# A change to a kernel

A Trainium2 kernel in Tile. Each change is traced through the code before it is run; then its result is given, and at the end why.

## The inputs

From the reference program:

~~~python
D_MODEL = 1024
BATCH = 1
SEQ = 512
DEPTH = 1
GRID_W = 64
CTX_LEN = 256
HEAD_DIM = 64
ATTN_Q_HEADS = 8
ATTN_KV_HEADS = 2
ATTN_GROUP = ATTN_Q_HEADS // ATTN_KV_HEADS
WINDOW = 128
ATTN_BLOCK = 128
ROPE_BASE = 10000.0
DN_HEADS = 8
DN_HEAD_DIM = 64
CONV_W = 3
CHUNK = 64
N_DIR = 2
D_FF = 4 * D_MODEL
EPS = 1e-6
NEG_INF = -1e30
ATTN_WIDTH = ATTN_Q_HEADS * HEAD_DIM
KV_WIDTH = ATTN_KV_HEADS * HEAD_DIM
DN_WIDTH = DN_HEADS * DN_HEAD_DIM
IN_SPLITS = (ATTN_WIDTH, KV_WIDTH, KV_WIDTH, DN_WIDTH, DN_WIDTH, DN_WIDTH, DN_WIDTH,
             N_DIR * DN_HEADS, N_DIR * DN_HEADS, D_MODEL, D_MODEL)
IN_WIDTH = 4 * DN_WIDTH + ATTN_WIDTH + 2 * KV_WIDTH + 2 * N_DIR * DN_HEADS + 2 * D_MODEL
kernel_name = "hybrid_swa_gdn_dit_layer"
_drawn_inputs = setup_inputs
def setup_inputs(seed: int = 0) -> dict:
    key = jax.random.key(seed)
    ks = jax.random.split(key, 24)
    f32 = jnp.float32
    nrm = lambda k, shape, s: jax.random.normal(k, shape, f32) * s
    dt = jnp.exp(jax.random.uniform(ks[12], (DEPTH, N_DIR, DN_HEADS), f32, np.log(1e-3), np.log(1e-1)))
    return {
        "x": nrm(ks[0], (BATCH, SEQ, D_MODEL), 1.0),
        "c": nrm(ks[1], (BATCH, D_MODEL), 1.0),
        "ctx": nrm(ks[2], (BATCH, CTX_LEN, D_MODEL), 1.0),
        "c_ctx": nrm(ks[3], (D_MODEL,), 1.0),
        "w_ada": nrm(ks[4], (DEPTH, D_MODEL, 6 * D_MODEL), 0.5 * D_MODEL ** -0.5),
        "b_ada": nrm(ks[5], (DEPTH, 6 * D_MODEL), 0.02),
        "g_norm1": 1.0 + nrm(ks[6], (DEPTH, D_MODEL), 0.1),
        "w_in": nrm(ks[7], (DEPTH, D_MODEL, IN_WIDTH), D_MODEL ** -0.5),
        "q_norm_g": 1.0 + nrm(ks[8], (DEPTH, HEAD_DIM), 0.1),
        "k_norm_g": 1.0 + nrm(ks[9], (DEPTH, HEAD_DIM), 0.1),
        "attn_sink": nrm(ks[10], (DEPTH, ATTN_Q_HEADS), 0.5),
        "conv_w": nrm(ks[11], (DEPTH, CONV_W, 3 * DN_WIDTH), CONV_W ** -0.5),
        "a_log": jnp.log(jax.random.uniform(ks[13], (DEPTH, N_DIR, DN_HEADS), f32, 1.0, 16.0)),
        "dt_bias": dt + jnp.log(-jnp.expm1(-dt)),
        "dn_norm_g": 1.0 + nrm(ks[14], (DEPTH, DN_HEAD_DIM), 0.1),
        "w_br_attn": nrm(ks[15], (DEPTH, ATTN_WIDTH, D_MODEL), ATTN_WIDTH ** -0.5),
        "w_br_dn": nrm(ks[16], (DEPTH, DN_WIDTH, D_MODEL), DN_WIDTH ** -0.5),
        "w_out": nrm(ks[17], (DEPTH, D_MODEL, D_MODEL), D_MODEL ** -0.5),
        "g_norm2": 1.0 + nrm(ks[18], (DEPTH, D_MODEL), 0.1),
        "w_mlp1": nrm(ks[19], (DEPTH, D_MODEL, D_FF), D_MODEL ** -0.5),
        "w_mlp2": nrm(ks[20], (DEPTH, D_FF, D_MODEL), D_FF ** -0.5),
    }
def setup_inputs(seed=0):
    import zlib
    import numpy as np
    out = dict(_drawn_inputs(seed))
    spreads = {}
    factors = {'ctx': 3.959,
     'g_norm1': 2.722,
     'q_norm_g': 8.0,
     'k_norm_g': 8.0,
     'attn_sink': 8.0,
     'dn_norm_g': 5.387}
    for name, (base, spread) in spreads.items():
        noise = np.random.default_rng([zlib.crc32(name.encode()), seed]).standard_normal(out[name].shape)
        drawn = base * np.exp(spread * noise) if base else spread * noise
        out[name] = __import__('jax').numpy.asarray(drawn.astype(out[name].dtype))
    for name, factor in factors.items():
        out[name] = (out[name] * factor).astype(out[name].dtype)
    return out
~~~

## The kernel

This version passes the check below. Parts that the changes do not touch are left out, as marked.

~~~python
import numpy as np
from contextlib import ExitStack
import concourse.bass as bass
import concourse.tile as tile
from concourse import mybir
from concourse._compat import with_exitstack
F32 = mybir.dt.float32
F32R = mybir.dt.float32r
BF16 = mybir.dt.bfloat16
AF = mybir.ActivationFunctionType
ALU = mybir.AluOpType
AX = mybir.AxisListType
PSUM = bass.MemoryType.PSUM
NU = 167
NWR, NWS = 4, 2
FILL = 144, 36, 36, (8, 7, 3)
INV = 2, 12, 18, 0
QTS = 7, 5, 4, 7, 3, 6, 10, 7
CO = 1
LEAD = 1
ATT = 32
NHALF = 3
CTXAT = 3
CTXS = {3: (), 4: (0,), 5: (1, 2, 3), 6: (4, 5), 7: (6, 7)}
WARM = 3, 3
NONES = 16
AHEAD = 2
LATE = 12
HPAUSE = 2
FPAUSE, CPAUSE = 12, 16
NPL = ()
WEARLY = 0
ND1 = 3
NGD = 5
P = 128
D = 1024
KT = D // P
SEQ = 512
CTX = 256
TOK = SEQ + CTX
HD = 64
NH = 8
CH = 64
HC = CH // 2
NCC = CTX // CH
NCL = SEQ // CH
NC_ = NCC + NCL
WINDOW = 128
EPS = 1e-6
NEG = -1e30
SET_L, SET_E, SET_S = "natural_log_exp_and_others", "exp_and_others", "silu_and_others"
TABLES = {AF.Ln: [SET_L], AF.Exp: [SET_L, SET_E], AF.Tanh: [SET_E, SET_S], AF.Silu: [SET_S]}
T_AK, T_AV, T_AQ = 0, 1, 2
T_DK, T_DV, T_DQ, T_DZ = 6, 10, 14, 18
T_GA, T_GD = 22, 30
N_IN = 38
class Buf:
    def __init__(self, arena, start, n, ap):
        self.arena, self.start, self.n, self.ap = arena, start, n, ap
    def __getitem__(self, k):
        return self.ap[k]
    def free(self):
        for i in range(self.start, self.start + self.n):
            assert self.arena.used[i]
            self.arena.used[i] = False
class Arena:
    def __init__(self, at, unit, n):
        self.at, self.unit, self.used, self.ptr = at, unit, [False] * n, 0
    def get(self, cols, keep=False):
        n, tot = -(-cols // self.unit), len(self.used)
        order = range(tot - n, -1, -1) if keep else [(self.ptr + i) % tot for i in range(tot)]
        for s in order:
            if s + n <= tot and not any(self.used[s:s + n]):
                break
        else:
            raise MemoryError(f"{cols} columns, {self.used.count(False)} units free")
        self.used[s:s + n] = [True] * n
        if not keep:
            self.ptr = (s + n) % tot
        return Buf(self, s, n, self.at(s * self.unit, cols))
@with_exitstack
def tile_layer(ctx: ExitStack, tc: tile.TileContext, I: dict, out: bass.AP, dbg=None):
    nc = tc.nc
    V, A, G, PE = nc.vector, nc.scalar, nc.gpsimd, nc.tensor
    base = -(-nc._sbuf_addr_for_side("left") // 32) * 32
    nc.alloc_sbuf_tensor("arena", [P, NU * 256], F32, side="left")
    const = ctx.enter_context(tc.tile_pool(name="const", bufs=1))
    sb = ctx.enter_context(tc.tile_pool(name="sb", bufs=1))
    ps = ctx.enter_context(tc.tile_pool(name="ps", bufs=1, space=PSUM))
    uid = [0]
    def nm(s):
        uid[0] += 1
        return f"{s}_{uid[0]}"
    mem = Arena(lambda o, n: nc.alloc_sbuf_tensor_at(nm("m"), [P, n], F32, offset=base + o * 4).ap(), 256, NU)
    psum = ps.tile([P, 8 * 512], F32, name="banks")
    banks = Arena(lambda o, n: psum[:, o:o + n], 512, 8)
    def small(shape, name, dt=F32, bufs=4, tag=None):
        return sb.tile(shape, dt, tag=tag or name, bufs=bufs, name=nm(name))
    alloc, bank = mem.get, lambda n=1: banks.get(n * 512)
    def cload(key, shape, dt=F32):
        t = const.tile(list(shape), F32, name=f"c_{key}")
        nc.sync.dma_start(out=t, in_=I[key])
        return t
    def dump(key, ap):
        if dbg is not None and key in dbg:
            nc.sync.dma_start(out=dbg[key], in_=ap)
    r32 = lambda ap: ap.bitcast(F32R)
    f32_ = lambda ap: ap.bitcast(F32)
    bc = lambda ap, n: ap.unsqueeze(2).broadcast_to([ap.shape[0], ap.shape[1], n])
    nosync = mybir.DependencyInfo(mybir.DependencyClass.NoSync, mybir.DependencyReason.DATA)
    actg = {"set": None, "head": None, "ops": []}
    def act(out_, in_, func, **kw):
        sets = TABLES.get(func)
        if sets and actg["set"] not in sets:
            head = A.preload_act_table_set(sets[0])
            for o in actg["ops"]:
                tc.add_manual_dep(head.ins, o.name, nosync, reason="table sets")
            actg.update(set=sets[0], head=head.ins, ops=[head.ins])
        r = A.activation(out_, in_, func, **kw)
        if sets:
            tc.add_manual_dep(r.ins, actg["head"].name, nosync, reason="table sets")
            actg["ops"].append(r.ins)
        return r
    cc = cload("cc", [P, KT, 2])
    prm = cload("prm", [P, 188])
    ones = const.tile([P, P], F32, name="ones")
    V.memset(ones, 1.0)
    epsc = const.tile([P, 1], F32, name="epsc")
    V.memset(epsc, EPS)
    epsc4 = const.tile([P, 1], F32, name="epsc4")
    V.memset(epsc4, 4 * EPS)
    onec = const.tile([P, 1], F32, name="onec")
# ... lines 133 to 138 left out
    qgs = const.tile([P, 1], F32, name="qgs")
# ... lines 140 to 147 left out
    nsink = const.tile([P, 8], F32, name="nsink")
    V.tensor_scalar(nsink, sink, -1.0, None, op0=ALU.mult)
    def split(src, hi, lo, eng=None):
        A.activation(r32(hi), src, AF.Copy)
        return (eng or V).tensor_tensor(r32(lo), src, hi, op=ALU.subtract)
    wb_ = banks.get(512, True)
    for _ in range(NONES):
        PE.matmul(wb_[:, :P], ones, ones, start=True, stop=True)
    wb_.free()
    scb = alloc(256)
# ... lines 158 to 160 left out
    bada1 = const.tile([P, KT], F32, name="bada1")
    V.tensor_scalar(bada1, bada[:, 8:16], 1.0, None, op0=ALU.add)
    line = [None]
    def pm(*args, **kw):
        m = PE.matmul(*args, **kw)
        if line[0]:
            tc.add_manual_dep(m.ins, line[0].ins.name, nosync, reason="front in order")
        line[0] = m
        return m
    ordered = [False]
    def mo(*args, **kw):
        return (pm if ordered[0] else PE.matmul)(*args, **kw)
    wbs, rps = [], []
    def wada(kt):
        if kt < 4:
            wbs.append(alloc(2048))
        nc.sync.dma_start(out=wbs[kt % 4].ap, in_=I["wada1"][kt])
    def strip(kt):
# ... lines 179 to 182 left out
        for half in range(2):
            for g in range(4):
                k = half * 4 + g
                pm(rp_[32 * g:32 * g + 32, :256], scond[:, k], wb[:, k * 256:(k + 1) * 256],
                   start=(half == 0), stop=(half == 1))
        if kt < 4:
# ... lines 189 to 191 left out
    def warm(kt, n):
        for _ in range(n):
            pm(rps[kt % 2][:, 384:512], ones, ones, start=True, stop=True)
    xs_, cs_ = alloc(8 * SEQ), alloc(8 * CTX)
    ebufs = [alloc(1024) for _ in range(8)]
    for k2 in range(KT // 2):
        nc.sync.dma_start(out=xs_[:, k2 * 1024:(k2 + 1) * 1024], in_=I["xT"][k2])
    def wfetch(src, n=KT):
        raw = sb.tile([P, KT, P], F32, tag="wr", bufs=NWR, name=nm("wr"))[:, :n]
        nc.sync.dma_start(out=raw, in_=src)
        return raw
# ... lines 203 to 206 left out
    modA = const.tile([P, KT, 2], F32, name="modA")
    modS = const.tile([P, KT, 2], F32, name="modS")
    row_ = {}
    def columns(kt):
        rp_ = rps[kt % 2]
        rb_ = alloc(256)
        row_[kt] = A.activation(rb_.ap, rp_[:, :256], AF.Copy)
        mp = rp_[:, 256:260].rearrange("p (h n) -> p h n", h=2)
        for half in range(2):
            pm(mp[:, half, :], rb_[:, half * P:(half + 1) * P], prm[:, 184:186], start=True, stop=True)
        rb_.free()
        V.tensor_scalar(modA[:, kt, :], mp[:, 0, :], bada1[:, kt:kt + 1], g1[:, kt:kt + 1], op0=ALU.add, op1=ALU.mult)
        V.tensor_scalar(modS[:, kt, :], mp[:, 1, :], bada[:, kt:kt + 1], None, op0=ALU.add)
        if kt > KT - 3:
            rp_.free()
    def wload(src, n=KT, bufs=None, raw=None, late=False):
        raw = wfetch(src, n) if raw is None else raw
        if bufs:
            hi, lo = (b.ap.rearrange("p (k c) -> p k c", k=KT) for b in bufs)
        else:
            hi, lo = (sb.tile([P, KT, P], F32, tag=t, bufs=NWS, name=nm(t))[:, :n] for t in ("wh", "wl"))
        h = A.activation(r32(hi), raw, AF.Copy)
        if len(early) < 4:
            tc.add_manual_dep(h.ins, row_[len(early)].ins.name, nosync, reason="behind its row")
        if hold:
            tc.add_manual_dep(h.ins, hold[0].ins.name, nosync, reason="behind the latents")
        if late:
            A.activation(r32(lo), hi, AF.Copy, scale=-1.0)
            G.dma_start(out=r32(lo), in_=src, accum_op=ALU.add)
        else:
            V.tensor_tensor(r32(lo), raw, hi, op=ALU.subtract)
        return r32(hi), r32(lo)
    early, hold = [], []
    def load_early():
        i = len(early)
        early.append((wload(I["win"][T_DK + i], bufs=ebufs[2 * i:2 * i + 2], raw=raws[i]), bank()))
# ... lines 243 to 246 left out
    def squares(src, nt, n):
        for i in range(nt):
            b = alloc(1024)
            A.activation(b.ap, src[:, i * 1024:(i + 1) * 1024], AF.Square)
            w = 512
            while w >= n:
                V.tensor_tensor(b[:, :w], b[:, :w], b[:, w:2 * w], op=ALU.add)
                w //= 2
            yield b
    def rms(sq, nt, n, r, mm):
        ss = bank()
        for i, b in enumerate(sq):
            mm(ss[:, :n], ones, b[:, :n], start=(i == 0), stop=(i == nt - 1))
            b.free()
        act(r, ss[:, :n], AF.Ln, bias=epsc, scale=1.0 / D)
        ss.free()
        act(r, r, AF.Exp, scale=-0.5)
# ... lines 264 to 274 left out
    def ab_strips(ab, hs, s):
        for g in range(4):
            m = pm(ab[32 * g:32 * g + 32], wab[:, 4 * s + g], hs[g][0].ap, start=(s == 0), stop=(s == 1))
            tc.add_manual_dep(m.ins, hs[-1][1].ins.name, nosync, reason="strips together")
        for _ in range(4):
            hs.pop(0)[0].free()
    def mm3(acc, w, xs, start=True, stop=True, ks=None, mm=PE.matmul):
        ks = list(range(len(xs))) if ks is None else ks
        n = len(ks)
        for i, k in enumerate(ks):
            xhi, xlo = xs[i]
            mm(acc, w[0][:, k, :], xhi, start=(start and i == 0), stop=False)
            mm(acc, w[0][:, k, :], xlo, start=False, stop=False)
            mm(acc, w[1][:, k, :], xhi, start=False, stop=(stop and i == n - 1))
    def modulate(t, src, r, sc, sh, hi, lo, eng=V, last=False):
        V.scalar_tensor_tensor(t, src, sc, r, op0=ALU.mult, op1=ALU.mult)
        A.activation(r32(hi), t, AF.Identity, bias=sh)
        m = eng.scalar_tensor_tensor(r32(lo), t, sh, hi, op0=ALU.add, op1=ALU.subtract)
        return (r32(hi), r32(lo)) if not last else m
    H, HCb = alloc(8 * 1024, True), alloc(8 * 512, True)
    hx, hc = [], []
    def context(kt):
        t = alloc(256)
        o = kt * 512
        hc.append(modulate(t.ap, ct_[kt], rc, modA[:, kt, 1:2], modS[:, kt, 1:2],
                           HCb[:, o:o + 256], HCb[:, o + 256:o + 512]))
        tc_.append((t, A.activation(t.ap, t.ap, AF.Identity, bias=modS[:, kt, 1:2])))
    def latent(kt):
        t = alloc(512)
        o = kt * 1024
        hx.append(modulate(t.ap, xt[kt], rx, modA[:, kt, 0:1], modS[:, kt, 0:1],
                           H[:, o:o + 512], H[:, o + 512:o + 1024]))
        lt[kt] = t
    def whole(kt):
        t = lt.pop(kt)
        h = alloc(512)
        m = A.activation(h.ap, t.ap, AF.Identity, bias=modS[:, kt, 0:1])
        if kt + 1 < KT:
            tc.add_manual_dep(m.ins, row_[kt + 1].ins.name, nosync, reason="behind the next row")
        tx.append((h, m))
        t.free()
    lt = {}
    def big(kt, *tiles):
        for i in tiles:
            w, acc = early[i]
            for j, (x, y) in enumerate(((0, 0), (0, 1), (1, 0))):
                pm(acc.ap, w[x][:, kt, :], hx[kt][y], start=(kt == j == 0), stop=(kt == KT - 1 and j == 2))
    latent(0)
    load_early()
# ... lines 324 to 347 left out
    for kt in range(3, KT):
# ... lines 349 to 361 left out
        if kt == 4:
            rms(csq, 2, CTX, rc, pm)
        big(kt, 2, 3)
        for i in CTXS[kt]:
# ... lines 366 to 387 left out
    mi = cload("mi", [P, 2, HC])
    nmask = cload("nmask", [P, 2, HC])
    tri_ = alloc(1280, True)
    nc.sync.dma_start(out=tri_.ap, in_=I["tri"])
    tri = tri_.ap.rearrange("p (n j) -> p n j", n=10)
    trr_ = alloc(512, True)
    trr = r32(trr_.ap.rearrange("p (n j) -> p n j", n=4))
    def wnext():
        w = wn.pop()
        if wq:
            wn.append(wq.pop(0)())
        hold.clear()
        return w
    def in_tile_steps(ti, with_ctx):
        w = wnext()
        acc = bank(2 if with_ctx else 1)
        parts = [(acc[:, :512], hx)] + ([(acc[:, 512:768], hc)] if with_ctx else [])
        for k in range(KT):
            for a, xs in parts:
                for x in xs[k]:
                    PE.matmul(a, w[0][:, k, :], x, start=(k == 0 and x is xs[k][0]), stop=False)
            if k % 2:
                yield
        for k in range(KT):
            for a, xs in parts:
                PE.matmul(a, w[1][:, k, :], xs[k][0], start=False, stop=(k == KT - 1))
            if k % 2 and k < KT - 1:
                yield
        return acc
    def in_tile(ti, with_ctx):
        g = in_tile_steps(ti, with_ctx)
        while True:
            try:
                next(g)
            except StopIteration as e:
                return e.value
    def qk_norm(acc, n, gain, turn=False):
        t = alloc(1024)
        raw, sq = t[:, :n], t[:, 512:512 + n]
        A.activation(sq, acc, AF.Square)
        A.activation(raw, acc, AF.Copy, scale=gain)
        ss = bank()
        PE.matmul(ss[:, :n], bones, sq, start=True, stop=True)
        if turn:
# ... lines 432 to 434 left out
            V.tensor_tensor(rot.ap, rot.ap, sint, op=ALU.mult)
            V.tensor_tensor(raw, raw, rot.ap, op=ALU.add)
            rot.free()
        act(sq, ss[:, :n], AF.Ln, bias=epsc, scale=1.0 / HD)
        ss.free()
        act(sq, sq, AF.Exp, scale=-0.5)
        V.tensor_tensor(raw, raw, sq, op=ALU.mult)
        return t
    Qb = [alloc(2048, True), alloc(2048, True)]
    Q = [b.ap.rearrange("p (b j t) -> p b j t", b=4, j=4) for b in Qb]
    KH, KLo = [alloc(768, True), alloc(768, True)], [alloc(768, True), alloc(768, True)]
    VS = alloc(1536, True)
# ... lines 447 to 449 left out
    def k_attn(acc):
        t = qk_norm(acc[:, :512], SEQ, kg, True)
        t2 = qk_norm(acc[:, 512:768], CTX, kg)
        acc.free()
        for src, o in ((t[:, :512], slice(0, 512)), (t2[:, :CTX], slice(512, 768))):
            for kv, r in enumerate(own):
                A.activation(r32(KH[kv][r, o]), src[r], AF.Copy)
                V.tensor_tensor(r32(KLo[kv][r, o]), src[r], KH[kv][r, o], op=ALU.subtract)
        for kv, r in enumerate(own):
            nc.scalar.dma_start(out=KH[kv][own[1 - kv]], in_=KH[kv][r])
        t.free()
        t2.free()
# ... lines 462 to 475 left out
    def q_attn(acc, j):
        t = qk_norm(acc.ap, SEQ, qgs, True)
        acc.free()
        src = t[:, :512].rearrange("p (b t) -> p b t", b=4)
        for kv, r in enumerate(own):
            split(src[r], Q[kv][r, :, j, :], Q[kv][own[1 - kv], :, j, :])
        t.free()
    pkd = {}
    def span(qb):
        b0, b1 = max(qb - 1, 0), min(qb + 1, 3)
        nb = b1 - b0 + 1
        return b0, b1, nb, nb * P + CTX
    def scores(qb, kv):
# ... lines 489 to 495 left out
        for j in range(4):
            qa = r32(Q[kv][:, qb, j, :])
            if nb == 2:
                s = bank()
                loc, sv = s[:, :nl], s.ap
                both = lambda t: r32(t.rearrange("p (s k) -> p s k", k=2 * P)[:, b0 // 2:3:2 - b0 // 2])
                PE.matmul(sv, qa, both(KH[kv].ap), start=True, stop=False)
                PE.matmul(sv, qa, both(KLo[kv].ap), start=False, stop=False)
            else:
                s = bank(2)
                loc, cx, sv = s[:, l0:512], s[:, 512:768], s[:, l0:768]
                PE.matmul(loc, qa, r32(KH[kv][:, ks]), start=True, stop=False)
                PE.matmul(cx, qa, r32(KH[kv][:, 512:]), start=True, stop=False)
                PE.matmul(loc, qa, r32(KLo[kv][:, ks]), start=False, stop=False)
                PE.matmul(cx, qa, r32(KLo[kv][:, 512:]), start=False, stop=True)
            if qb > 0:
                PE.matmul(loc[:, :P], identb, maskb[:, 0, :], start=False, stop=(qb == 3))
            if qb < 3:
                PE.matmul(loc[:, nl - P:], identb, maskb[:, 1, :], start=False, stop=True)
            V.tensor_reduce(st[:, 0, j:j + 1], sv, axis=AX.X, op=ALU.max)
            V.tensor_scalar(st[:, 1, j:j + 1], st[:, 0, j:j + 1], -1.0, nsk[:, j:j + 1], op0=ALU.mult, op1=ALU.min)
# ... lines 517 to 525 left out
        act(st[:, 3], st[:, 3], AF.Exp)
        V.tensor_tensor(st[:, 2], st[:, 2], st[:, 3], op=ALU.add)
        V.reciprocal(st[:, 2], st[:, 2])
        pkd[qb, kv] += (st,)
        yield
    yab = {}
    def outputs(qb, kv):
# ... lines 533 to 535 left out
        cols = [b0 + b for b in range(nb)] + [4, 5]
        prev = None
        def values(at, ph, last):
            m = len(at)
            for y, b in enumerate(ph):
                for x, i in enumerate(at):
                    v = r32(VS[:, cols[i] * 256 + kv * P:cols[i] * 256 + (kv + 1) * P])
                    PE.matmul(pv.ap, v, r32(b[:, x * 512:x * 512 + 512]), start=(i == y == 0),
                              stop=(last and x == m - 1 and y == 1))
            for b in ph:
                b.free()
        for at in (range(i, min(i + 2, len(cols))) for i in range(0, len(cols), 2)):
# ... lines 548 to 555 left out
            if prev:
                values(*prev, False)
            prev = at, ph
            yield
# ... lines 560 to 565 left out
        A.activation(ya[r], pv[own[1 - kv]], AF.Copy)
        V.tensor_tensor(ya[r], ya[r], pv[r], op=ALU.add)
        pv.free()
        st = pkd.pop((qb, kv))[2]
# ... lines 570 to 572 left out
        V.tensor_tensor(ya[r], ya[r], rb[r], op=ALU.mult)
# ... lines 574 to 578 left out
    def weave(*work):
        done = [0] * len(work)
        while True:
            left = [(d / n, i) for i, (d, (_, n)) in enumerate(zip(done, work)) if d < n]
            if not left:
                break
            i = min(left)[1]
            next(work[i][0], None)
            done[i] += 1
    def conv(y, acc, ci):
        n = y.shape[-1]
        w = [cw[:, 3 * ci + j:3 * ci + j + 1] for j in range(3)]
        a = A.activation(y, acc, AF.Copy, scale=w[1])
        b = V.scalar_tensor_tensor(y[:, 1:], acc[:, :n - 1], w[0], y[:, 1:], op0=ALU.mult, op1=ALU.add)
        c = V.scalar_tensor_tensor(y[:, :n - 1], acc[:, 1:], w[2], y[:, :n - 1], op0=ALU.mult, op1=ALU.add)
        return a, b, c
    def silu2(y, x):
        t = alloc(x.shape[-1])
        act(t.ap, x, AF.Tanh, scale=0.5)
        V.scalar_tensor_tensor(y, t.ap, 1.0, x, op0=ALU.add, op1=ALU.mult)
        t.free()
    def l2n(y, scale, parts, eps, squares=True):
# ... lines 601 to 617 left out
    def kv_tile(ti, ci, dst):
        acc = in_tile(ti, True)
        conv(dst[:, :SEQ], acc[:, :512], ci)
        conv(dst[:, SEQ:TOK], acc[:, 512:768], ci)
        acc.free()
    kT = [alloc(TOK, True) for _ in range(4)]
    nega = const.tile([32, 1], F32, name="nega")
# ... lines 625 to 627 left out
    def early_tile(q):
        w, acc = early[q]
        ctx_ = bank()
        a, b, c = conv(kT[q][:, :SEQ], acc.ap, 4 + q)
        if convs:
            tc.add_manual_dep(a.ins, convs[-1][0].ins.name, nosync, reason="tiles in turn")
            tc.add_manual_dep(b.ins, convs[-1][1].ins.name, nosync, reason="tiles in turn")
        convs.append((a, c))
        acc.free()
        acc = ctx_
        mm3(acc[:, :CTX], w, hc, mm=pm)
        conv(kT[q][:, SEQ:TOK], acc[:, :CTX], 4 + q)
        acc.free()
    early_tile(0)
    four = const.tile([P, 32], F32, name="four")
    V.tensor_reduce(four, ident.rearrange("p (g i) -> p i g", g=4), axis=AX.X, op=ALU.add)
    gb = alloc(TOK)
    t, t2 = alloc(TOK), alloc(TOK)
    mx, be = t2[0:32], gb[32:64]
    for src, cols in ((abx, slice(0, SEQ)), (abc, slice(SEQ, TOK))):
        A.activation(t[:, cols], src[:, :cols.stop - cols.start], AF.Copy)
        src.free()
    abs_ = bank(2)
    for cols in (slice(0, SEQ), slice(SEQ, TOK)):
        pm(abs_[0:32, cols], four, t[:, cols], start=True, stop=True)
    ad = t[0:32]
    A.activation(ad, abs_[0:32, :TOK], AF.Identity, bias=dtb[0:32])
    abs_.free()
    early_tile(1)
    V.scalar_tensor_tensor(mx, ad, -1.0, ad, op0=ALU.mult, op1=ALU.max)
    act(mx, mx, AF.Exp, scale=-1.0)
    act(mx, mx, AF.Ln, bias=onec[0:32])
    V.scalar_tensor_tensor(mx, ad, 0.0, mx, op0=ALU.max, op1=ALU.add)
    V.tensor_scalar(gb[0:32], mx, nega, None, op0=ALU.mult)
    act(be, ad, AF.Exp, scale=-1.0)
    act(be, be, AF.Ln, bias=onec[32:64])
    be_ = act(be, be, AF.Exp, scale=-1.0)
    t.free()
    t2.free()
    early_tile(2)
    early_tile(3)
    hold.append(convs[-1][0])
    for b in ebufs:
        b.free()
    for q in range(4):
        act(kT[q].ap, kT[q].ap, AF.Silu)
    def col(c):
        return SEQ + c * CH if c < NCC else (c - NCC) * CH
    NM = NC_ * 4
    quad = lambda a, h: slice(64 * a + 32 * h, 64 * a + 32 * h + 32)
    gp = bank()
    gpv = gp[:, :NC_ * 16].rearrange("p (c q x d) -> p c q x d", c=NC_, q=4, x=2)
    for c in range(NC_):
        for a in range(2):
            PE.matmul(gp[64 * a:64 * a + 64, c * 16:c * 16 + 16], gb[0:64, col(c):col(c) + CH],
                      selq[0:64, a * 16:a * 16 + 16], start=True, stop=True)
    gb.free()
    gtok = const.tile([P, 2, NM], F32, name="gtok")
    btok = const.tile([P, 2, NM], F32, name="btok")
    for x, dst in ((0, gtok), (1, btok)):
        V.tensor_copy(dst.rearrange("p d (c q) -> p c q d", q=4), gpv[:, :, :, x, :])
    gp.free()
    gsp = const.tile([P, 2, 2, NM], F32, name="gsp")
    l2 = split(gtok, gsp[:, 0], gsp[:, 1])
    for n in range(2):
        m = A.activation(trr[:, 2 * n:2 * n + 2], tri[:, 8 * n:8 * n + 2], AF.Copy)
        tc.add_manual_dep(m.ins, be_.ins.name, nosync, reason="behind the gates")
    identb = const.tile([P, P], BF16, name="identb")
    V.tensor_copy(identb, ident)
    maskb = const.tile([P, 2, P], BF16, name="maskb")
    mt = alloc(256)
    nc.sync.dma_start(out=mt.ap, in_=I["masks"])
    m = V.tensor_copy(maskb, mt.ap.rearrange("p (d k) -> p d k", d=2))
    tc.add_manual_dep(m.ins, l2.ins.name, nosync, reason="masks behind the gates")
    mt.free()
    nc.sync.dma_start(out=cost, in_=I["cost"])
    nc.sync.dma_start(out=sint, in_=I["sint"])
    mem.ptr = 9
    eg = const.tile([P, 6, NM], F32, name="eg")
    eG, tb, tbO = eg[:, 0:2], eg[:, 2:4], eg[:, 4]
    egl = eg[:, 5:6]
    egl = const.tile([P, 2, NM], F32, name="egl")
    egp = bank()
    for d in range(2):
        PE.matmul(egp[:, d * NM:(d + 1) * NM], tri[:, 2 + d, :], gtok[:, d], start=True, stop=True)
        PE.matmul(egp[:, (2 + d) * NM:(3 + d) * NM], tri[:, 4 + d, :], gtok[:, d], start=True, stop=True)
    for d in range(2):
        PE.matmul(egp[:, 4 * NM:5 * NM], tri[:, 6 + d, :], gtok[:, d], start=(d == 0), stop=(d == 1))
    PE.matmul(egp[:, 5 * NM:7 * NM], bones, gtok.rearrange("p d m -> p (d m)"), start=True, stop=True)
    act(eg[:, 0:5].rearrange("p n m -> p (n m)"), egp[:, :5 * NM], AF.Exp)
    act(egl.rearrange("p d m -> p (d m)"), egp[:, 5 * NM:7 * NM], AF.Exp)
    egp.free()
    V.tensor_tensor(tb, tb, btok, op=ALU.mult)
    bO = const.tile([P, NM], F32, name="bO")
    V.tensor_scalar(bO, btok[:, 0], nh[:, 0:1], None, op0=ALU.mult)
    V.scalar_tensor_tensor(bO, btok[:, 1], nh[:, 1:2], bO, op0=ALU.mult, op1=ALU.add)
    V.tensor_tensor(tbO, tbO, bO, op=ALU.mult)
    neg = [alloc(1024), alloc(1024), alloc(1024)]
    ED = [alloc(1024, True) for _ in range(2)]
    EO = alloc(1024, True)
    NTO = [alloc(512, True) for _ in range(3)]
    v3 = lambda ap, n=HC: ap.rearrange("p (m i) -> p m i", i=n)
    def half_products(dst, gi, src):
        for i in range(16):
            if i == 8:
                yield
            c, q = gi * 4 + i // 4, i % 4
            for h in range(2):
                for a in range(2):
                    r = slice(64 * a, 64 * a + 64)
                    o = col(c) + HC * h
                    both = src[q][r, col(c):col(c) + CH].rearrange("p (x j) -> p x j", x=2)
                    PE.matmul(dst[quad(a, h), i * CH:(i + 1) * CH].rearrange("p (x j) -> p x j", x=2),
                              kT[q][r, o:o + HC], both[:, ::-1] if h else both, start=True, stop=True)
    def diag_off(dst):
        v = dst.ap.rearrange("p (m x i) -> p x m i", x=2, i=HC)
        return v[:, 0], v[:, 1]
    last_ = []
    def chunk_mats(gi):
        ms = slice(gi * 16, gi * 16 + 16)
        kk = bank(2)
        kD, kO = diag_off(kk)
        for _ in half_products(kk, gi, kT):
            for _ in range(HPAUSE):
                yield
        yield
        dO = bank()
        for d in range(2):
            mg, mb = alloc(1024), alloc(512)
            row = lambda m_: m_[:, d, :].unsqueeze(1).broadcast_to([P, 16, HC])
            V.tensor_tensor(v3(mb.ap), row(nmask), bc(btok[:, d, ms], HC), op=ALU.mult)
            dp = bank()
            for x in range(2):
                gx = mg[:, x * 512:x * 512 + 512]
                V.tensor_tensor(v3(r32(gx)), row(mi), bc(gsp[:, x, d, ms], HC), op=ALU.mult)
                PE.matmul(dp.ap, trr[:, d, :], r32(gx), start=(x == 0), stop=(x == 1))
                PE.matmul(dO.ap, trr[:, 2 + d, :], r32(gx), start=(d == x == 0), stop=(d == x == 1))
            mg.free()
            if gi == 0:
                eb = alloc(512)
                e, na = eb.ap, neg[0][:, d * 512:d * 512 + 512]
            else:
                o = (gi - 1) * 512
                e, na = ED[d][:, o:o + 512], neg[1 + d][:, o:o + 512]
            act(e, dp.ap, AF.Exp)
            dp.free()
            V.tensor_tensor(e, e, mb.ap, op=ALU.mult)
            mb.free()
            V.tensor_tensor(v3(na), v3(e), kD, op=ALU.mult)
            if gi == 0:
                eb.free()
            yield
        eb = alloc(512) if gi == 0 else None
        e = eb.ap if gi == 0 else EO[:, (gi - 1) * 512:gi * 512]
        act(e, dO.ap, AF.Exp)
        V.tensor_tensor(v3(e), v3(e), bc(tbO[:, ms], HC), op=ALU.mult)
        m = V.tensor_tensor(v3(NTO[gi].ap), v3(e), kO, op=ALU.mult)
        last_[:] = [m]
        for b in (kk, dO, eb):
            if b:
                b.free()
        yield
    mat = lambda ap: ap.rearrange("p (r s) -> p r s", s=HC)
    def fw(src, t):
        m = V.transpose(mat(t), src.rearrange("p (m i) -> p i m", i=HC))
        tc.add_manual_dep(m.ins, last_[0].ins.name, nosync, reason="behind the chunks")
    def bw(src, t):
        m = V.transpose(t.rearrange("p (j i) -> p i j", i=HC), src.rearrange("p (m i) -> p i m", i=HC))
        tc.add_manual_dep(m.ins, last_[0].ins.name, nosync, reason="behind the chunks")
    X, X3 = [], []
    def new_x(n):
        b = alloc(1024 * n, True)
        v = b.ap.rearrange("p (n r s) -> p n r s", n=n, s=HC)
        X.append((b, v))
        X3.extend(v[:, i] for i in range(n))
    def invert(x, mask=None):
        v = x[1]
        n = v.shape[1]
        xt_ = alloc(512 * n)
        for j in range(1, HC - 1):
            nr = HC - 1 - j
            o = 256 * n * (j % 2)
            t = xt_[:, o:o + n * nr * j].rearrange("p (n r c) -> p n r c", n=n, c=j)
            full = [P, n, nr, j]
            V.tensor_tensor(t, v[:, :, j + 1:, j:j + 1].broadcast_to(full), v[:, :, j:j + 1, 0:j].broadcast_to(full), op=ALU.mult)
            V.tensor_tensor(v[:, :, j + 1:, 0:j], v[:, :, j + 1:, 0:j], t, op=ALU.add)
            yield
        xt_.free()
        if mask is not None:
            V.tensor_tensor(x[0].ap, x[0].ap, mask, op=ALU.mult)
        V.memset(x[0].ap.rearrange("p (n e) -> p n e", n=n)[:, :, 0:HC * HC:HC + 1], 1.0)
        yield
    def back(dst, g, swap):
        V.transpose(dst.rearrange("p m i -> p i m"), X3[g].rearrange("p r s -> p s r") if swap else X3[g])
    def combine(nto, XTf, XRf, XTb, XRb, XAf, XAb, inplace):
        Y, Ys = bank(), alloc(512)
        nt = v3(nto.ap)
        for i in range(16):
            o = slice(i * HC, (i + 1) * HC)
            for a in range(2):
                lo, hi = quad(a, 0), quad(a, 1)
                PE.matmul(Y[hi, o], nt[lo, i], XRf[lo, i], start=True, stop=True)
                PE.matmul(Y[lo, o], nt[hi, i], XRb[hi, i], start=True, stop=True)
# ... lines 831 to 833 left out
        XO = bank()
# ... lines 835 to 840 left out
        Ys.free()
        xo = v3(XO.ap)
        if not inplace:
            A.activation(XAf[:, :, :HC], XTf, AF.Copy)
# ... lines 845 to 855 left out
    def tok_major(src, dst, cs):
        for c0 in cs[::2]:
            pt = bank()
            for q in range(4):
                PE.transpose(pt[:, q * P:(q + 1) * P], src[q][:, col(c0):col(c0) + P], ident)
            p4 = pt.ap.rearrange("p (q a f) -> p q a f", q=4, a=2)
            for i in range(2):
                o = (c0 + i - cs[0]) * 256
                for a in range(2):
                    A.activation(dst[64 * a:64 * a + 64, o:o + 256].rearrange("p (q f) -> p q f", q=4),
                                 p4[64 * i:64 * i + 64, :, a, :], AF.Copy)
            pt.free()
    KTM, VTM = [None] * 3, [None] * 3
    qT = []
    def q_tile(q):
        acc = yield from in_tile_steps(T_DQ + q, False)
        qT.append(alloc(SEQ, True))
        conv(qT[q].ap, acc.ap, 0 + q)
        acc.free()
        yield
    def mats():
        for q in range(4):
            l2n(kT[q].ap, 1.0, ((0, SEQ), (SEQ, TOK)), epsc, False)
            yield
        for gi in range(3):
            yield from chunk_mats(gi)
    def attn_in():
# ... lines 883 to 885 left out
        for ti, finish in todo:
            g = in_tile_steps(ti, ti in (T_AK, T_AV))
            while True:
# ... lines 889 to 893 left out
                left -= 1
                if done and not left:
                    done[0](done[1])
                yield
# ... lines 898 to 910 left out
    bw(neg[0].ap, xb.ap)
    V.tensor_tensor(X[0][0].ap, X[0][0].ap, xb.ap, op=ALU.add)
    xb.free()
    neg[0].free()
    mem.ptr = 21
    vT = []
    def v_tile(q):
        vT.append(alloc(TOK, True))
        kv_tile(T_DV + q, 8 + q, vT[q])
    pre = []
    def invert_all():
        yield from invert(X[0], lowm.ap)
        pre.append(True)
        lowm.free()
        new_x(2)
        fw(neg[1].ap, X[1][0][:, :1024])
        bw(neg[2].ap, X[1][0][:, 1024:])
        neg[1].free()
        neg[2].free()
        yield
        yield from invert(X[1])
    inv = invert_all()
    def run_inv(n):
        for _ in range(n):
            next(inv, None)
    def seq(*fs):
        for f in fs:
            f()
            yield
# ... lines 940 to 944 left out
    XA = [None, None]
    v64 = lambda ap: ap.rearrange("p (m i) -> p m i", i=CH)
    def silu_v():
        for q in range(4):
            silu2(vT[q].ap, vT[q].ap)
    def to_tokens(dst, src, g):
        dst[g] = alloc(1024, True)
        tok_major(src, dst[g], range(4 * g, 4 * g + 4))
    def combine0():
# ... lines 954 to 956 left out
        nat, swp = alloc(1024), alloc(1024)
        back(v3(nat.ap), 0, False)
        back(v3(swp.ap), 0, True)
        X[0][0].free()
        na, sw = v3(nat.ap), v3(swp.ap)
        yield
        yield from combine(NTO[0], na[:, :16], sw[:, :16], sw[:, 16:], na[:, 16:], v64(XA[0][0].ap), v64(XA[0][1].ap), False)
        nat.free()
        swp.free()
# ... lines 966 to 968 left out
    def gate_tiles(todo):
        for kind, i in todo:
# ... lines 971 to 975 left out
            if kind == T_GA:
                g = alloc(SEQ)
                act(g.ap, acc.ap, AF.Tanh, scale=0.5)
                V.scalar_tensor_tensor(gat[i].ap, g.ap, 1.0, gat[i].ap, op0=ALU.add, op1=ALU.mult)
                g.free()
            else:
# ... lines 982 to 988 left out
    def q_tiles():
        for q in range(4):
            yield from q_tile(q)
        for n, _ in enumerate(gate_tiles(gates[:ND1])):
            if n % 3 == 2:
                yield
# ... lines 995 to 1008 left out
    def br_a():
        for ct in range(8):
# ... lines 1011 to 1013 left out
            for j in range(4):
                for p, (x, y) in enumerate(((0, 0), (0, 1), (1, 0))):
                    mo(pa.ap, w[x][:, j, :], r32(Q[y][:, :, j, :]), start=(j == p == 0), stop=(j == 3 and p == 2))
                    yield
            A.activation(gat[ct].ap, pa.ap, AF.Copy)
# ... lines 1019 to 1024 left out
    modT = const.tile([P, 4, 8], F32, name="modT")
    const.tile([P, 8], F32, name="pad")
    def late_mod(grp):
        for j in range(8):
            wa = sb.tile([P, KT, P], F32, tag="wr", bufs=NWR, name=nm("wa")).rearrange("p k c -> p (k c)")
            nc.sync.dma_start(out=wa, in_=I["wada2"][grp, j])
            t = alloc(1024)
            op = V.scalar_tensor_tensor(t.ap, wa, 0.5, scr.ap, op0=ALU.mult, op1=ALU.mult, accum_out=modT[:, grp, j:j + 1])
            behind(op, tail[0] if grp == 3 else None)
            t.free()
            if j == 7:
                V.tensor_tensor(modT[:, grp], modT[:, grp], bada[:, 16 + 8 * grp:24 + 8 * grp], op=ALU.add)
            yield
    late = (x for grp in range(4) for x in late_mod(grp))
    late_n = [0]
    def filler():
        yield from br_a()
        yield from gate_tiles(gates[ND1:12 + NGD])
    fill = filler()
    def run_late(n):
        for _ in range(n):
            if late_n[0] < 24:
                late_n[0] += 1
                next(late)
    def run_fill(n):
        for _ in range(n):
            next(fill, None)
    eGs = const.tile([P, 2, NM], F32, name="eGs")
    for r in range(2):
        A.activation(eGs[64 * r:64 * r + 64], eG[64 * (1 - r):64 * (1 - r) + 64], AF.Copy)
    def run_both(n):
        for _ in range(n):
            next(fill, None)
            both[0] += 1
            if both[0] % LATE == 0:
                run_late(1)
# ... lines 1061 to 1066 left out
    def chain_step(d, step):
# ... lines 1068 to 1075 left out
        if S is not None:
# ... lines 1077 to 1082 left out
            R = Rb.ap
            V.tensor_tensor(hv(R), hv(z[:, 0:256]), bc(eG[:, d, m4], HD), op=ALU.mult)
            mark[0] = V.scalar_tensor_tensor(R, vt, -0.5, R, op0=ALU.mult, op1=ALU.add)
        else:
            R = vt
# ... lines 1088 to 1095 left out
        if not last:
            uk = alloc(256)
            mark[0] = V.tensor_tensor(hv(uk.ap), hv(u), bc(tb[:, d, m4], HD), op=ALU.mult)
        if lat:
            us, zqb = alloc(256), alloc(256)
# ... lines 1101 to 1131 left out
        if lat:
            us.free()
            dst = ot_[:, cl * 256:(cl + 1) * 256]
            if step - NCC < NCL // 2:
                V.tensor_tensor(dst, zq, oi[:, :256], op=ALU.add)
                oi.free()
            else:
                V.tensor_tensor(zq, zq, oi[:, :256], op=ALU.add)
                oi.free()
                after.append((dst, zqb, cl))
                return
            zqb.free()
    after, mark = [], [None]
    tail = [None]
    def behind(op, other=None):
        other = other or mark[0]
        if other:
            tc.add_manual_dep(op.ins, other.ins.name, nosync, reason="behind the chain")
    def add_up():
        while after:
            dst, b, cl = after.pop(0)
            behind(V.tensor_tensor(dst, dst, b.ap, op=ALU.add))
            A.activation(b.ap, dst, AF.Square)
            V.tensor_reduce(oss[:, cl], hv(b.ap), axis=AX.X, op=ALU.add)
            b.free()
    def steps(r):
        for step in r:
            both = [chain_step(d, step) for d in range(2)]
            for n in range(3):
                for g in both:
                    next(g, None)
                if n == 1:
                    add_up()
                yield
        add_up()
    def rest():
        for q in range(4):
            l2n(qT[q].ap, HD ** -0.5, ((0, SEQ),), epsc4)
            yield
        for g in (1, 2):
            to_tokens(VTM, vT, g)
            yield
        for t in vT:
            t.free()
        for g in (1, 2):
            to_tokens(KTM, kT, g)
            yield
# ... lines 1179 to 1189 left out
    for d in range(2):
# ... lines 1191 to 1193 left out
        back(xa[d][:, :, :HC], 1 + d, d == 1)
        back(v3(xr[d].ap), 1 + d, d == 0)
    X[1][0].free()
    xr3 = [v3(b.ap) for b in xr]
    for g in range(2):
        ms = slice(16 * g, 16 * g + 16)
        f, b = xa[0][:, ms], xa[1][:, ms]
        run_fill(FILL[1] - CPAUSE)
        for n, _ in enumerate(combine(NTO[1 + g], f[:, :, :HC], xr3[0][:, ms], b[:, :, :HC], xr3[1][:, ms], f, b, True)):
            if n == 0:
                run_fill(CPAUSE)
# ... lines 1205 to 1207 left out
    IA = [alloc(2048, True), alloc(2048, True)]
    scan = steps(range(NCC, NC_))
    ia = [v64(b.ap) for b in IA]
    for g in range(2):
        ms = slice(16 * g, 16 * g + 16)
        es = slice(512 * g, 512 * g + 512)
        if g:
# ... lines 1215 to 1223 left out
        for d in range(2):
            behind(V.tensor_tensor(ia[d][:, ms, :HC], v3(ED[d][:, es]), qD, op=ALU.mult))
        behind(V.tensor_tensor(v3(EO[:, es]), v3(EO[:, es]), qO, op=ALU.mult))
        qq_.free()
        eo = v3(EO[:, es])
        for a in range(2):
            lo, hi = quad(a, 0), quad(a, 1)
            for d in range(2):
                V.tensor_copy(ia[d][hi, ms, HC:], ia[d][hi, ms, :HC])
            A.activation(ia[0][lo, ms, HC:], eo[lo], AF.Copy)
            A.activation(ia[1][hi, ms, :HC], eo[hi], AF.Copy)
            G.memset(ia[0][hi, ms, :HC], 0.0)
            G.memset(ia[1][lo, ms, HC:], 0.0)
    for b in ED + [EO]:
        b.free()
# ... lines 1239 to 1241 left out
    run_fill(14)
    line[0], ordered[0] = None, True
    for n, _ in enumerate(scan, 2):
        run_fill(FILL[3][n % 3])
        if n % 3 == 1 or n in (6, 12, 18):
            run_late(1)
    ordered[0] = False
    run_late(1)
    for _ in fill:
# ... lines 1251 to 1254 left out
    V.tensor_scalar(gdnh, gdn, 0.5, None, op0=ALU.mult)
# ... lines 1256 to 1260 left out
    on = alloc(2048)
    nv = lambda ap: ap.rearrange("p (n v) -> p n v", v=HD)
    for g in range(2):
        cs_ = slice(g * 1024, g * 1024 + 1024)
        V.tensor_tensor(nv(on[:, cs_]), nv(ot_[:, cs_]), bc(osf[:, g * 16:g * 16 + 16], HD), op=ALU.mult)
    for qq in range(2):
        pt = bank(2)
# ... lines 1268 to 1279 left out
    on.free()
    ot_.free()
    dump("yd0", yd[0][:, :512])
    for _ in gate_tiles(gates[12 + NGD:]):
        pass
    H.free()
    Y = [alloc(1024) for _ in range(8)]
    for ct in range(8):
        w = wnext()
        run_late(ct % 2)
        pd = bank()
        mm3(pd.ap, w, [(r32(b[:, :512]), r32(b[:, 512:])) for b in yd])
        g = gdt[ct].ap
        V.scalar_tensor_tensor(g, g, 1.0, pd.ap, op0=ALU.add, op1=ALU.mult)
        pd.free()
        V.tensor_tensor(g, g, gat[ct].ap, op=ALU.add)
        split(g, Y[ct][:, :512], Y[ct][:, 512:])
    for b in yd + gdt + gat:
        b.free()
    gt1h = small([P, 8], "gt1h", bufs=1)
    V.tensor_scalar(gt1h, modT[:, 0], 0.5, None, op0=ALU.mult)
    X1 = alloc(8 * SEQ, True)
    for k2 in range(4):
        nc.sync.dma_start(out=X1[:, k2 * 1024:(k2 + 1) * 1024], in_=I["xT"][k2])
    xn_ = [X1[:, k * SEQ:(k + 1) * SEQ] for k in range(8)]
    ssq = alloc(512)
    ys = [(r32(b[:, :512]), r32(b[:, 512:])) for b in Y]
    halves = [slice(0, 256), slice(256, 512)]
    cut = lambda xs, cols: [(hi[:, cols], lo[:, cols]) for hi, lo in xs]
    def residual(ct, acc, cols):
        x = xn_[ct][:, cols]
        V.scalar_tensor_tensor(x, acc.ap[:, cols], gt1h[:, ct:ct + 1], x, op0=ALU.mult, op1=ALU.add)
        sq = ssq if ct == 0 else alloc(512)
        A.activation(sq[:, cols], x, AF.Square)
        if ct:
            V.tensor_tensor(ssq[:, cols], ssq[:, cols], sq[:, cols], op=ALU.add)
            sq.free()
    for ct in range(8 - NHALF):
        w = wnext()
        acc = bank()
        mm3(acc.ap, w, ys)
        run_late(1)
        residual(ct, acc, slice(0, 512))
        acc.free()
    run_late(24)
    rx = alloc(512)
    mA = small([P, 8], "mA2", bufs=1)
    V.scalar_tensor_tensor(mA, modT[:, 2], 1.0, g2, op0=ALU.add, op1=ALU.mult)
    HM = alloc(8 * 1024, True)
    ms = [(r32(HM[:, k * 1024:k * 1024 + 512]), r32(HM[:, k * 1024 + 512:k * 1024 + 1024])) for k in range(KT)]
    wlast = [wnext() for _ in range(NHALF)]
    accs = [bank() for _ in range(NHALF)]
    wfirst = []
    def norm(cols):
        ssx = bank()
        PE.matmul(ssx[:, cols], ones, ssq[:, cols], start=True, stop=True)
        act(rx[:, cols], ssx[:, cols], AF.Ln, bias=epsc, scale=1.0 / D)
        ssx.free()
        act(rx[:, cols], rx[:, cols], AF.Exp, scale=-0.5)
        for kt in range(KT):
            t = alloc(256)
            modulate(t.ap, xn_[kt][:, cols], rx[:, cols], mA[:, kt:kt + 1], modT[:, 1, kt:kt + 1],
                     f32_(ms[kt][0][:, cols]), f32_(ms[kt][1][:, cols]),
                     G if kt in NPL else V, True)
            t.free()
    first = []
    def load_first():
        for i in range(NHALF):
            bufs = [alloc(1024), alloc(1024)]
            first.append([bufs, wload(I["wm1"][i], bufs=bufs)])
    if WEARLY:
        load_first()
    for n, cols in enumerate(halves):
        for i in range(NHALF):
            if n and i == NHALF - 1:
                norm(halves[0])
            mm3(accs[i][:, cols], wlast[i], cut(ys, cols))
            residual(8 - NHALF + i, accs[i], cols)
    for b in accs:
        b.free()
    if not WEARLY:
        load_first()
    for f in first:
        f.append(bank())
    for n, cols in enumerate(halves):
        for i, (_, w, acc) in enumerate(first):
            mm3(acc[:, cols], w, cut(ms, cols))
            if n == i == 0:
                norm(halves[1])
    for b in [ssq, rx]:
        b.free()
    for b in Y:
        b.free()
    FT = 8
    for hf in range(4):
        act_ = []
        for f in range(FT):
            if first:
                bufs, _, acc = first.pop(0)
            else:
                bufs = [alloc(1024), alloc(1024)]
                w = wload(I["wm1"][hf * FT + f], bufs=bufs)
                acc = bank()
                mm3(acc.ap, w, ms)
            r, hl = alloc(1024), alloc(1024)
            A.activation(r[:, :512], acc.ap, AF.Relu)
            acc.free()
            tail[0] = V.tensor_tensor(r[:, 512:], r[:, :512], r[:, :512], op=ALU.mult)
            split(r[:, 512:], hl[:, :512], hl[:, 512:])
            for b in bufs + [r]:
                b.free()
            act_.append(hl)
            if hf == 0:
                next(late)
        if hf == 0:
            for _ in late:
                pass
            scr.free()
        xs = [(r32(b[:, :512]), r32(b[:, 512:])) for b in act_]
        for ct in range(8):
            acc = bank()
            bufs = [alloc(1024), alloc(1024)]
            w = wload(I["wm2"][ct * 4 + hf], bufs=bufs)
            mm3(acc.ap, w, xs)
            V.scalar_tensor_tensor(xn_[ct], acc.ap, modT[:, 3, ct:ct + 1], xn_[ct], op0=ALU.mult, op1=ALU.add)
            for b in bufs + [acc]:
                b.free()
            if hf == 3:
                nc.sync.dma_start(out=out[ct], in_=xn_[ct])
        for b in act_:
            b.free()
def _constants():
    c = {}
    i = np.arange(P)
    c["ident"] = np.eye(P, dtype=np.float32)
    c["bones"] = (i[:, None] // 64 == i[None] // 64).astype(np.float32)
    m = np.zeros((P, 2, P), np.float32)
    m[:, 0] = np.where(i[None] >= i[:, None], 0.0, NEG)
    m[:, 1] = np.where(i[None] <= i[:, None], 0.0, NEG)
    c["masks"] = m.reshape(P, 256)
    nf = HD // 4
    fr = (np.float32(10000.0) ** (-np.arange(nf, dtype=np.float32) / np.float32(nf))).astype(np.float32)
# ... lines 1422 to 1426 left out
    c["cost"] = np.tile(np.cos(ang).astype(np.float32), (2, 1))
    c["sint"] = np.tile((np.sin(ang) * sgn).astype(np.float32), (2, 1))
# ... lines 1429 to 1438 left out
    c["mi"] = np.stack([l <= j, l >= j], 1).astype(np.float32)
    c["nmask"] = -np.stack([j >= l, j <= l], 1).astype(np.float32)
    r = np.arange(HC)
    c["lowm"] = np.tile((r[:, None] > r[None]).astype(np.float32).reshape(1, -1), (P, 1))
    return c
def pack(i):
    def blk(w):
        k, n = w.shape
        return np.ascontiguousarray(w.reshape(k // P, P, n // P, P).transpose(2, 1, 0, 3))
    cols = lambda v: v.reshape(-1, P).T
# ... lines 1449 to 1477 left out
    prm[:, 64] = np.tile(i["q_norm_g"][0], 2)
    prm[:, 65] = np.tile(i["k_norm_g"][0], 2)
    prm[:, 66] = np.tile(i["dn_norm_g"][0], 2)
# ... lines 1481 to 1497 left out
def kernel(**inputs):
    import concourse.bacc as bacc
    from concourse.bass_utils import run_bass_kernel_spmd
    arrays = pack({k: np.asarray(v) for k, v in inputs.items()})
    nc = bacc.Bacc("TRN2", target_bir_lowering=False, num_devices=1)
    aps = {k: nc.dram_tensor(f"in_{k}", v.shape, mybir.dt.from_np(v.dtype), kind="ExternalInput").ap()
           for k, v in arrays.items()}
    out = nc.dram_tensor("out_0", (KT, P, SEQ), F32, kind="ExternalOutput").ap()
# ... lines 1506 to 1511 left out
~~~

## The check

Each version is built for the chip and then run in the instruction-level simulator with its race detector on. The run must end, and the outputs must be finite and agree with the reference within bounds. A version can fail by a data race, a semaphore race, a deadlock, NaN or inf, wrong values, a read of memory that it has not written, or a refusal by the build. The simulator fills memory that was never written with NaN and refuses most reads of bytes that still belong to an earlier tile. Tile gives a tile its slot at its first write; tiles of one tag take their slots in the order in which the code first writes them, while other ready work may be reordered; a deadlock over slots is found when the kernel is built. The race detector takes semaphore waits and drains, with what follows from them, as order. Queue order serves between TensorE's matmuls and transposes, except in the row-tile case below; on another engine it does not order a compute instruction's write after an earlier compute instruction's read, whatever the distance. It also counts as data races, when nothing orders them, two engines on one PSUM bank and 32-partition quadrant, reads included; two matmuls from different row tiles of one tiling mode into one bank and quadrant; and two Pool instructions in which different Q7 cores both read or both write the same 16 partitions, the cores being counted from each operand's start partition. A wait on an engine's compute instruction covers its earlier compute instructions. Most reads of SBUF or PSUM bytes last written under another tensor's name are refused, padding included.

## Change 1, to the kernel above

~~~diff
--- before.py
+++ after.py
@@ -1332,7 +1332,7 @@
     wfirst = []
     def norm(cols):
         ssx = bank()
-        PE.matmul(ssx[:, cols], ones, ssq[:, cols], start=True, stop=True)
+        pm(ssx[:, cols], ones, ssq[:, cols], start=True, stop=True)
         act(rx[:, cols], ssx[:, cols], AF.Ln, bias=epsc, scale=1.0 / D)
         ssx.free()
         act(rx[:, cols], rx[:, cols], AF.Exp, scale=-0.5)
@@ -1349,11 +1349,12 @@
             first.append([bufs, wload(I["wm1"][i], bufs=bufs)])
     if WEARLY:
         load_first()
+    line[0] = None
     for n, cols in enumerate(halves):
         for i in range(NHALF):
-            if n and i == NHALF - 1:
+            if n and i == 1:
                 norm(halves[0])
-            mm3(accs[i][:, cols], wlast[i], cut(ys, cols))
+            mm3(accs[i][:, cols], wlast[i], cut(ys, cols), mm=pm)
             residual(8 - NHALF + i, accs[i], cols)
     for b in accs:
         b.free()
@@ -1363,7 +1364,7 @@
         f.append(bank())
     for n, cols in enumerate(halves):
         for i, (_, w, acc) in enumerate(first):
-            mm3(acc[:, cols], w, cut(ms, cols))
+            mm3(acc[:, cols], w, cut(ms, cols), mm=pm)
             if n == i == 0:
                 norm(halves[1])
     for b in [ssq, rx]:
~~~

### Trace

1. The diff, hunk by hunk.
 - `norm`: the matmul into `ssx[:, cols]` becomes `pm`, so it joins the `line` chain.
 - `line[0] = None` is set before the split loop. `norm(halves[0])` moves from before n=1, i=2 to before n=1, i=1. The `wlast` matmuls (`accs`, `ys`) go through `pm`.
 - The `first` matmuls (`acc`, `ms`) go through `pm`.

2. What `pm` adds: `tc.add_manual_dep(m.ins, line[0].ins.name, nosync, ...)`. Each matmul gets an edge to the previous `pm`, so the scheduler may not place it earlier. The reset drops the edge to the last matmul that went through `pm` in the scan loop. The new order is: i=0, 1, 2 on half 0; i=0 on half 1; the ssx matmul; i=1, 2 on half 1; then the `first` loop.

3. Is `ssq` half 0 complete at the moved norm? `residual(8 - NHALF + i, accs[i], cols)` ran for ct 5, 6, 7 on 0:256 in trip n=0, and ct 0 to 4 ran over 0:512. `xn_` half 0 is likewise final. `rx[:, 0:256]`, `mA` and `HM` half 0 do not touch half 1. The moved read has its writers before it.

4. PSUM. `accs` holds three banks and `ssx` a fourth, of eight. Half 1 restarts with `start=True` in a bank whose half 0 group has stopped; the bits are cleared, but the data of half 0 stays, as the Trainium skill's PSUM page says of `first_mm`. DVE's half 0 read against PE's half 1 write is one bank of the tracked tile `psum`, so that pair is serialized. No bank fault appears.

5. Arena. `residual` takes 512 columns and frees them; `norm` takes 256 eight times and frees them. The same requests come in another order, with no new live buffer. `t` is fully written before its reads. Nothing grows.

6. Which slots hold `wlast`? `wlast = [wnext() for _ in range(NHALF)]` takes three weights. `wnext` pops `wn` and calls `wq.pop(0)()`, one prefetch ahead. The contents of `wq` are in left-out lines. `wload` without `bufs` takes `tag=t, bufs=NWS` for `wh` and `wl`, and NWS is 2. The printed calls of `wload` (`load_early`, `load_first`, wm1, wm2) all pass `bufs`, so the two-slot path serves the queue; `wnext` returns no buffer for its caller to free, and no caller frees one.

7. Do three weights over two slots close into a cycle? Let W0, W1, W2 be `wlast[0..2]`. W0 and W2 share a slot of `wh` (and of `wl`). W2's first write, `A.activation(r32(hi), raw, AF.Copy)`, waits for the release of W0, which needs every accessor of W0. Those include n=1, i=0: `mm3(accs[0][:, 256:512], wlast[0], ...)`.
 Before the change, that matmul needed only W0, `ys`, and the read of `accs[0]` half 0 by residual(5). It could be scheduled ahead of n=0, i=2, since nothing tied the two. After it ran, W0 was released, W2 was written, and n=0, i=2 followed.

8. The same with the chain. Trips by hand:
 - n=0, i=0 uses W0 (slot 0) and runs.
 - n=0, i=1 uses W1 (slot 1) and runs.
 - n=0, i=2 reads W2, which has no slot while W0 is live.
 - n=1, i=0 is the last reader of W0, and now has a `line` edge through the matmuls of n=0, i=2.
 Thus W2's write waits for W0's release, the release waits for n=1, i=0, that waits for n=0, i=2, and that waits for W2's write. The loop closes. NoSync adds no semaphore, but it still binds the scheduler's order, and slots are given in that scheduling.

9. Can another order escape? W2 cannot take W1's slot usefully: n=1, i=1 is a reader of W1 and is later still in the chain. Moving norm is irrelevant. Neither choice of slot frees one in time.

10. The rest. In the `first` loop the weights lie in arena buffers (`bufs=bufs`), three pairs held together, and their `raw` tiles have early readers. norm(halves[1]) after i=0 needs only half 1 residuals. `act` table edges all point backwards. No second cycle is seen there.

11. Weighing. Data order, banks and space hold. The forecast rests on the slot cycle of step 8, certain on every schedule if the queue uses the `wh`/`wl` path, as the printed `wload` indicates; the one reservation is the left-out definition of `wq`. The build should find that the instructions can never be placed.

Verdict before the run: it deadlocks (chance of passing: 6 in 100).

### Result

The version deadlocked.

~~~text
DeadlockException: Deadlock detected!
Tile wh_617_5867 (needed by I-5869, InstActivation from kernel.py::228) is waiting for a slot of tag 'wh' of pool 'sb' (bufs=2); all of that tag's slots are held by wh_607_5823, wh_614_5861.
Tile wr_664_6304 (needed by I-6305, InstDMACopy from kernel.py::201) is waiting for a slot of tag 'wr' of pool 'sb' (bufs=4); all of that tag's slots are held by wa_652_6278, wa_656_6288, wa_660_6298, wr_616_5865.
If the tiles on a line above must be live at the same time, raise bufs= for their tag or give some of them another tag.
  line 1507, in kernel: with tile.TileContext(nc) as tc:
~~~

## Trying a fix

Step 8 found it: wh_617_5867 is W2, wh_607_5823 and wh_614_5861 are W0 and W1. The wr_664_6304 line follows from wr_616_5865. The repair issues W0's half 1 before W2's half 0; the `first` loop uses arena buffers and needs none.

~~~diff
--- before.py
+++ after.py
@@ -1351,10 +1351,10 @@
         load_first()
     line[0] = None
-    for n, cols in enumerate(halves):
-        for i in range(NHALF):
-            if n and i == 1:
-                norm(halves[0])
-            mm3(accs[i][:, cols], wlast[i], cut(ys, cols), mm=pm)
-            residual(8 - NHALF + i, accs[i], cols)
+    for n, i in ((0, 0), (0, 1), (1, 0), (0, 2), (1, 1), (1, 2)):
+        cols = halves[n]
+        if n and i == 1:
+            norm(halves[0])
+        mm3(accs[i][:, cols], wlast[i], cut(ys, cols), mm=pm)
+        residual(8 - NHALF + i, accs[i], cols)
     for b in accs:
         b.free()
~~~

Both halves of W0 now precede W2's first matmul in the chain, so W0's release no longer waits for W2. `norm(halves[0])` still follows all three half 0 residuals and precedes the half 1 work of W1 and W2. The halves of `ssq` are disjoint, and the arena and bank requests keep their sizes. What remains is a cycle in the chained `first` loop that the first fault hid; its edges all point backwards, so a pass is likely. Chance of passing: 90 in 100.

The patched version passed the check.

The run confirms that the new order builds and agrees with the reference; the patched version was not run on a chip. It also shows that no cycle was left in the chained `first` loop. The three `wa` tiles in the second line of the message are held by the same cycle as `wr_616_5865`: `behind` puts their readers after `tail[0]`, which needs the chained `first` matmuls. The patch cures the fault for the check and keeps the chain and the moved `norm`. It gives up the matmuls of n=1, i=0 between the last half 0 group and the `ssx` matmul, which waits on `residual` for ct 7 in both orders. Raising `NWS` is another place, its space untested.

## Why change 1 failed

The deciding rule comes from the code and the message: a `nosync` edge in `pm` adds no semaphore, yet it binds the order in which Tile schedules instructions, so it can close a loop with a slot's release.

The kernel before the change also passed three weights through two slots. It was protected because n=1, i=0 could be scheduled before n=0, i=2, which freed `W0`. The patched version writes that order down.

On a chip. The build stops while the instructions are being ordered, so no program exists and nothing reaches a chip.

The trace in hindsight. The forecast of a deadlock was right. Step 8 decided it by running the trips by hand, and step 9, which rules out the other slot, also holds. Step 6 rested on the left-out `wq` for "one prefetch ahead" and for the `wh`/`wl` path; the result settles the path, since the waiting tile has that tag and its two slots. Which `wlast` entry each name belongs to remains likely. The patched version, which changes the order of the trips alone, bears out the cycle.

To carry over. When matmuls are chained in program order over a loop that revisits its weights, count at each matmul the tiles of a tag that it reads, or that were read before it and are read again after it, against `bufs` of that tag. If a matmul needs a tile without a slot while every slot is held by a tile with a reader ordered after that matmul, the build deadlocks.
